# A change to a kernel

A Trainium2 kernel in Tile for eight cores. Each change is traced through the code before it is run; then its result is given, and at the end why.

## The inputs

From the reference program:

~~~python
D_MODEL = 1024
BATCH = 1
SEQ = 1024
DEPTH = 1
N_MIXERS = 2
EPS = 1e-6
GDN_QK_HEADS = 8
GDN_V_HEADS = 16
GDN_HEAD_DIM = 128
GDN_CONV = 4
GDN_CHUNK = 64
GDN_QK_W = GDN_QK_HEADS * GDN_HEAD_DIM
GDN_V_W = GDN_V_HEADS * GDN_HEAD_DIM
GDN_CONV_W = 2 * GDN_QK_W + GDN_V_W
GDN_IN = GDN_CONV_W + GDN_V_W + 2 * GDN_V_HEADS
NSA_HEADS = 16
NSA_GROUPS = 4
NSA_HPG = NSA_HEADS // NSA_GROUPS
NSA_HEAD_DIM = 64
NSA_CMP_LEN = 32
NSA_CMP_STRIDE = 16
NSA_SLC_LEN = 64
NSA_TOP_K = 8
NSA_WINDOW = 512
NSA_QBLOCK = 128
NSA_Q_W = NSA_HEADS * NSA_HEAD_DIM
NSA_KV_W = NSA_GROUPS * NSA_HEAD_DIM
NSA_IN = 2 * NSA_Q_W + 6 * NSA_KV_W + 3 * NSA_HEADS
REL_BUCKETS = 32
REL_MAX_DIST = 128
NEG_INF = -1e30
kernel_name = 'hybrid_gdn_nsa_adaln'
_drawn_inputs = setup_float32
def setup_float32(seed: int = 0) -> dict:
    key = jax.random.key(0)
    ks = jax.random.split(key, 20)
    n_a = (DEPTH + N_MIXERS - 1) // N_MIXERS
    n_b = DEPTH // N_MIXERS
    nrm = lambda k, shape, scale: jax.random.normal(k, shape, jnp.float32) * scale
    dt = jnp.exp(jax.random.uniform(ks[7], (n_a, GDN_V_HEADS), jnp.float32, math.log(1e-3), math.log(1e-1)))
    return {
        'x': nrm(ks[0], (BATCH, SEQ, D_MODEL), 1.0),
        'c': nrm(ks[1], (BATCH, D_MODEL), 1.0),
        'ada_w': nrm(ks[2], (DEPTH, D_MODEL, 3 * D_MODEL), D_MODEL ** -0.5),
        'ada_b': nrm(ks[3], (DEPTH, 3 * D_MODEL), 0.01),
        'norm_g': 1.0 + nrm(ks[4], (DEPTH, D_MODEL), 0.05),
        'gdn_w_in': nrm(ks[5], (n_a, D_MODEL, GDN_IN), D_MODEL ** -0.5),
        'gdn_conv_w': nrm(ks[6], (n_a, GDN_CONV, GDN_CONV_W), GDN_CONV ** -0.5),
        'gdn_a_log': jnp.log(jax.random.uniform(ks[8], (n_a, GDN_V_HEADS), jnp.float32, 1.0, 16.0)),
        'gdn_dt_bias': dt + jnp.log(-jnp.expm1(-dt)),
        'gdn_norm_w': 1.0 + nrm(ks[9], (n_a, GDN_HEAD_DIM), 0.05),
        'gdn_w_out': nrm(ks[10], (n_a, GDN_V_W, D_MODEL), GDN_V_W ** -0.5),
        'nsa_w_in': nrm(ks[11], (n_b, D_MODEL, NSA_IN), D_MODEL ** -0.5),
        'nsa_cmp_pos': nrm(ks[12], (n_b, 2, NSA_CMP_LEN, NSA_HEAD_DIM), 0.1),
        'nsa_cmp_w1': nrm(ks[13], (n_b, 2, NSA_CMP_LEN * NSA_HEAD_DIM, NSA_HEAD_DIM), (NSA_CMP_LEN * NSA_HEAD_DIM) ** -0.5),
        'nsa_cmp_w2': nrm(ks[14], (n_b, 2, NSA_HEAD_DIM, NSA_HEAD_DIM), NSA_HEAD_DIM ** -0.5),
        'nsa_w_out': nrm(ks[15], (n_b, NSA_Q_W, D_MODEL), NSA_Q_W ** -0.5),
        'rel_bias': nrm(ks[16], (REL_BUCKETS, NSA_HEADS), 0.5),
        'final_g': 1.0 + nrm(ks[17], (D_MODEL,), 0.05),
    }
def setup_float32(seed=0):
    import zlib
    import numpy as np
    out = dict(_drawn_inputs(seed))
    spreads = {}
    factors = {'ada_b': 5.087}
    for name, (base, spread) in spreads.items():
        noise = np.random.default_rng([zlib.crc32(name.encode()), seed]).standard_normal(out[name].shape)
        drawn = base * np.exp(spread * noise) if base else spread * noise
        out[name] = jnp.asarray(drawn.astype(out[name].dtype))
    for name, factor in factors.items():
        out[name] = (out[name] * factor).astype(out[name].dtype)
    return out
def setup_inputs():
    return {k: jnp.asarray(v).astype(jnp.bfloat16) for k, v in setup_float32(0).items()}
~~~

## The kernel

This version passes the check below.

~~~python
import concourse.bass as bass
import concourse.tile as tile
from concourse import mybir
from concourse.kernels.custom_comms.mesh import tile_mesh_allgather_device, tile_mesh_alltoall_device
BF = mybir.dt.bfloat16
F16 = mybir.dt.float16
F = mybir.dt.float32
ALU = mybir.AluOpType
AF = mybir.ActivationFunctionType
CORES = ("core_a", "core_b", "hbm")
GROUPS = [list(range(8))]
PIECES = [(0, 256), (256, 256), (512, 256), (768, 256)]
NQ = 4
EPS = 1e-6
def input_shard_spec():
    return {"ada_w": (None, None, CORES), "ada_b": (None, CORES)}
def kernel(tc, ins, outs):
    nc = tc.nc
    V, A, P, T = nc.vector, nc.scalar, nc.gpsimd, nc.tensor
    PE = []
    off = 0
    for s, n in PIECES:
        PE.append((s, n, n // 8, off))
        off += n // 8
    with (
        tc.sbuf_pool(name="const", bufs=1) as cp,
        tc.sbuf_pool(name="work", bufs=2) as wp,
        tc.psum_pool(name="ps", bufs=2) as pp,
        tc.psum_pool(name="ps1", bufs=1) as p1,
    ):
        def run(*gens):
            gens = list(gens)
            while gens:
                for g_ in list(gens):
                    if next(g_, 0) == 0:
                        gens.remove(g_)
        def chain(*gens):
            for g_ in gens:
                yield from g_
        def mmt(name="mm"):
            return pp.tile([128, 512], F, name=name, tag="mm")
        def gt(name="g"):
            return p1.tile([128, 512], F, name=name, tag="g")
        misc = p1.tile([128, 512], F, name="misc")
        def sct(w, n):
            if w == "B":
                return misc[:, 0:256]
            return p1.tile([128, n], F, name="sc" + w, tag="sc" + w)
        def ivx():
            return misc[:, 256:512]
        def tpt(name="tp"):
            return p1.tile([128, 1024], BF, name=name, tag="tp")
        def ivt(q):
            return p1.tile([128, 512], F, name="iv", tag=f"iv{q % 2}")
        x = ins["x"][0]
        st = cp.tile([19, 128], BF, name="st")
        st2 = cp.tile([25, 128], BF, name="st2")
        ada = cp.tile([128, 8, 384], BF, name="ada")
        nc.scalar.dma_start(out=ada[:], in_=ins["ada_w"][0].rearrange("(k p) c -> p k c", p=128))
        pid = nc.sync.partition_id()
        nc.scalar.dma_start(out=st[0:8, :], in_=ins["c"][0].rearrange("(k p) -> k p", p=128))
        nc.scalar.dma_start(out=st[16:19, :], in_=ins["ada_b"][0].rearrange("(k p) -> k p", p=128))
        nc.scalar.dma_start(out=st[8:16, :], in_=ins["norm_g"][0].rearrange("(k p) -> k p", p=128))
        xs = cp.tile([128, 1024], BF, name="xs")
        for (s, n, tk, o) in PE:
            nc.sync.dma_start(out=xs[o:o + tk, :], in_=x[bass.ds(pid * tk + s, tk), :])
        W = cp.tile([128, 8, 772], BF, name="W")
        win = ins["gdn_w_in"][0].rearrange("(k p) c -> p k c", p=128)
        cw = ins["gdn_conv_w"][0]
        nc.sync.dma_start(out=W[:, :, 128:256], in_=win[:, :, bass.ds(pid * 128 + 1024, 128)])
        nc.sync.dma_start(out=W[:, :, 0:128], in_=win[:, :, bass.ds(pid * 128, 128)])
        nc.sync.dma_start(out=st2[12:16, :], in_=cw[:, bass.ds(pid * 128 + 1024, 128)])
        nc.sync.dma_start(out=st2[8:12, :], in_=cw[:, bass.ds(pid * 128, 128)])
        nc.sync.dma_start(out=W[:, :, 256:512], in_=win[:, :, bass.ds(pid * 256 + 2048, 256)])
        nc.sync.dma_start(out=st2[16:20, :], in_=cw[:, bass.ds(pid * 256 + 2048, 128)])
        nc.sync.dma_start(out=st2[20:24, :], in_=cw[:, bass.ds(pid * 256 + 2176, 128)])
        nc.sync.dma_start(out=st2[24:25, :], in_=ins["gdn_norm_w"][:, :])
        nc.sync.dma_start(out=st2[0:8, :], in_=ins["final_g"][:].rearrange("(k p) -> k p", p=128))
        with nc.allow_non_contiguous_dma(reason="four columns"):
            nc.sync.dma_start(out=W[:, :, 768:770], in_=win[:, :, bass.ds(pid * 2 + 6144, 2)])
            nc.sync.dma_start(out=W[:, :, 770:772], in_=win[:, :, bass.ds(pid * 2 + 6160, 2)])
        al = cp.tile([128, 4], BF, name="al")
        nc.sync.dma_start(out=al[:, 0:2], in_=ins["gdn_a_log"][0:1, bass.ds(pid * 2, 2)].broadcast_to([128, 2]))
        nc.sync.dma_start(out=al[:, 2:4], in_=ins["gdn_dt_bias"][0:1, bass.ds(pid * 2, 2)].broadcast_to([128, 2]))
        nc.sync.dma_start(out=W[:, :, 512:768], in_=win[:, :, bass.ds(pid * 256 + 4096, 256)])
        WO = cp.tile([128, 16, 1024], BF, name="WO")
        wov = ins["gdn_w_out"][0].rearrange("(k p) c -> p k c", p=128)
        ident = cp.tile([128, 128], BF, name="ident")
        ones = cp.tile([128, 128], BF, name="ones")
        nones = cp.tile([128, 128], BF, name="nones")
        tri = cp.tile([128, 128], BF, name="tri")
        onesf = cp.tile([128, 128], F, name="onesf")
        trif = cp.tile([128, 128], F, name="trif")
        mQ = cp.tile([128, 4, 128], BF, name="mQ")
        mA = cp.tile([128, 4, 128], BF, name="mA")
        nhalf = cp.tile([128, 16], F, name="nhalf")
        V.memset(ones[:], 1.0)
        V.memset(nones[:], -1.0)
        V.memset(onesf[:], 1.0)
        V.memset(nhalf[:], -0.5)
        P.affine_select(out=ident[:], in_=ones[:], pattern=[[-1, 128]], base=0, channel_multiplier=1,
                        compare_op=ALU.is_equal, fill=0.0)
        P.affine_select(out=tri[:], in_=ones[:], pattern=[[1, 128]], base=0, channel_multiplier=-1,
                        compare_op=ALU.is_ge, fill=0.0)
        P.affine_select(out=trif[:], in_=onesf[:], pattern=[[1, 128]], base=0, channel_multiplier=-1,
                        compare_op=ALU.is_ge, fill=0.0)
        V.memset(mQ[:], 0.0)
        V.memset(mA[:], 0.0)
        P.affine_select(out=mQ[:], in_=mQ[:], pattern=[[0, 4], [1, 128]], base=0, channel_multiplier=-1,
                        compare_op=ALU.is_ge, fill=-1e30)
        P.affine_select(out=mA[:], in_=mA[:], pattern=[[0, 4], [-1, 128]], base=0, channel_multiplier=1,
                        compare_op=ALU.is_gt, fill=-1e30)
        id64 = cp.tile([128, 4, 64], F16, name="id64")
        masks = cp.tile([128, 3, 64], F16, name="masks")
        bms = []
        for w in (16, 32, 64):
            bm = wp.tile([128, 128 // w, w], BF, name=f"bm{w}", bufs=1)
            P.affine_select(out=bm[:], in_=ones[:].rearrange("p (a b) -> p a b", b=w), pattern=[[-w, 128 // w], [0, w]],
                            base=0, channel_multiplier=1, compare_op=ALU.is_ge, fill=0.0)
            P.affine_select(out=bm[:], in_=bm[:], pattern=[[w, 128 // w], [0, w]], base=w - 1,
                            channel_multiplier=-1, compare_op=ALU.is_ge, fill=0.0)
            bms.append(bm[:].rearrange("p a b -> p (a b)"))
        V.tensor_tensor(out=id64[:, 0, :], in0=ident[:, 0:64], in1=ident[:, 64:128], op=ALU.add)
        V.tensor_copy(id64[:, 1:4, :], id64[:, 0:1, :].broadcast_to([128, 3, 64]))
        for i in range(3):
            V.tensor_tensor(out=masks[:, i, :], in0=bms[i][:, 0:64], in1=bms[i][:, 64:128], op=ALU.add)
        for i in (2, 1):
            V.tensor_tensor(out=masks[:, i, :], in0=masks[:, i, :], in1=masks[:, i - 1, :], op=ALU.subtract)
        sel = cp.tile([128, 4], F, name="sel")
        V.tensor_tensor(out=sel[:], in0=ident[:, 28:32], in1=ident[:, 60:64], op=ALU.add)
        for j in (2, 3):
            V.tensor_tensor(out=sel[:], in0=sel[:], in1=ident[:, 32 * j + 28:32 * j + 32], op=ALU.add)
        tp = tpt()
        T.transpose(tp[:, 0:19], st[:], ident[0:19, 0:19])
        cs = cp.tile([128, 19], F, name="cs")
        V.tensor_copy(cs[:], tp[:, 0:19])
        ct = cp.tile([128, 8], F, name="ct")
        A.activation(ct[:], cs[:, 0:8], AF.Tanh, scale=0.5)
        cond = cp.tile([128, 8], BF, name="cond")
        V.scalar_tensor_tensor(out=cond[:], in0=ct[:], scalar=1.0, in1=cs[:, 0:8], op0=ALU.add, op1=ALU.mult)
        pm = mmt("pm")
        for j in range(3):
            for k in range(8):
                T.matmul(pm[:, j:j + 1], ada[:, k, j * 128:(j + 1) * 128], cond[:, k:k + 1],
                         start=(k == 0), stop=(k == 7))
        modl = cp.tile([128, 3], F, name="modl")
        V.scalar_tensor_tensor(out=modl[:], in0=pm[:, 0:3], scalar=0.5, in1=cs[:, 16:19], op0=ALU.mult, op1=ALU.add)
        mod8 = cp.tile([128, 8, 3], F, name="mod8")
        tile_mesh_allgather_device(tc, mod8[:], modl[:], "R p f -> S p R f", replica_groups=GROUPS)
        sqj = wp.tile([128, 1024], BF, name="sqj", bufs=1)
        xss = cp.tile([128, 1], F, name="xss")
        A.activation(sqj[:], xs[:], AF.Square, accum_out=xss[:])
        xms = cp.tile([128, 1], F, name="xms")
        V.tensor_scalar(out=xms[:], in0=xss[:], scalar1=1.0 / 1024, scalar2=EPS, op0=ALU.mult, op1=ALU.add)
        xr = cp.tile([128, 1], F, name="xr")
        P.tensor_tensor(out=xr[:], in0=xms[:], in1=nhalf[:, 0:1], op=ALU.pow)
        xn = wp.tile([128, 1024], BF, name="xn", tag="yo")
        V.tensor_scalar(out=xn[:], in0=xs[:], scalar1=xr[:], scalar2=None, op0=ALU.mult)
        modf = mod8[:].rearrange("p r j -> p (r j)")
        gs = cp.tile([128, 8], F, name="gs")
        V.scalar_tensor_tensor(out=gs[:], in0=modf[:, 8:16], scalar=1.0, in1=cs[:, 8:16], op0=ALU.add, op1=ALU.mult)
        xl = [cp.tile([128, 8, 32], BF, name=f"xl{q}") for q in range(NQ)]
        tp = tpt()
        for k in range(8):
            T.transpose(tp[:, k * 128:(k + 1) * 128], xn[:, k * 128:(k + 1) * 128], ident[:])
        pwm = mmt("pwm")
        for i in range(12):
            T.matmul(pwm[:], xn[:, 0:128], xn[:, 0:512], start=True, stop=True)
        tpq = tp[:].rearrange("p (k q t) -> p q k t", k=8, q=4)
        for q in range(NQ):
            xm = wp.tile([128, 8, 32], F, name="xm")
            V.tensor_tensor(out=xm[:], in0=tpq[:, q], in1=gs[:].unsqueeze(2).broadcast_to([128, 8, 32]), op=ALU.mult)
            V.tensor_tensor(out=xl[q][:], in0=xm[:], in1=modf[:, 0:8].unsqueeze(2).broadcast_to([128, 8, 32]), op=ALU.add)
        evall = cp.tile([128, NQ, 2048], BF, name="evall")
        ev = [evall[:, q, :].rearrange("p (r k t) -> p r k t", r=8, k=8) for q in range(NQ)]
        with tc.collective(replica_groups=GROUPS, shared_outs=[evall[:, q, :] for q in range(NQ)], sems=NQ) as cc:
            for q in range(NQ):
                cc.remote_dma_broadcast_einops(evall[:, q, :].rearrange("p (r f) -> p r f", r=8),
                                               xl[q][:].rearrange("p k t -> p (k t)"),
                                               remote_sem=cc.sems[q], repeat="R p f -> S p R f")
            for q in range(NQ):
                cc.wait_inc(cc.sems[q], 16, acquire=[evall[:, q, :]])
        for g in range(4):
            V.tensor_copy(WO[0:1, g * 4, 0:1], ev[NQ - 1][0:1, 0, 0, 0:1])
            nc.sync.dma_start(out=WO[:, g * 4:g * 4 + 4, :], in_=wov[:, g * 4:g * 4 + 4, :])
        tp = tpt()
        T.transpose(tp[:, 0:25], st2[:], ident[0:25, 0:25])
        cs2 = cp.tile([128, 25], F, name="cs2")
        V.tensor_copy(cs2[:], tp[:, 0:25])
        cd = cp.tile([128, 16, 128], BF, name="cd")
        for i in range(16):
            V.tensor_scalar(out=cd[:, i, :], in0=ident[:], scalar1=cs2[:, 8 + i:9 + i], scalar2=None, op0=ALU.mult)
        nw = cp.tile([128, 1], F, name="nw")
        V.tensor_scalar(out=nw[:], in0=cs2[:, 24:25], scalar1=0.5, scalar2=None, op0=ALU.mult)
        xT = cp.tile([128, 8, 128], BF, name="xT")
        tp = tpt()
        for k in range(8):
            T.transpose(tp[:, k * 128:(k + 1) * 128], xs[:, k * 128:(k + 1) * 128], ident[:])
        A.copy(xT[:].rearrange("p k i -> p (k i)"), tp[:])
        halo = [None]
        qkv = cp.tile([128, 4, 1024], BF, name="qkv")
        zs = cp.tile([128, 2, 1024], BF, name="zs")
        Ub, T64b = [], []
        for i in range(NQ):
            u = cp.tile([128, 4, 128], F16, name=f"U{i}")
            P.memset(u[:], 0.0)
            Ub.append(u)
            u = cp.tile([64, 4, 64], F16, name=f"T64{i}")
            P.memset(u[:], 0.0)
            T64b.append(u)
        S = []
        for h in range(2):
            s0 = wp.tile([128, 128], BF, name=f"S{h}", tag=f"S{h}")
            V.memset(s0[:], 0.0)
            S.append(s0)
        def proj(q):
            t0 = q * 256
            pre = wp.tile([128, 4, 259], BF, name="pre")
            if q == 0:
                V.memset(pre[:, :, 0:3], 0.0)
            else:
                V.tensor_copy(pre[:, :, 0:3], halo[0][:, :, 256:259])
            halo[0] = pre
            for tp2 in (0, 1, 2):
                ps = mmt("pj")
                for j in range(2):
                    t = tp2 * 2 + j
                    for k in range(8):
                        T.matmul(ps[:, j * 256:(j + 1) * 256], W[:, k, t * 128:(t + 1) * 128], ev[q][:, :, k, :],
                                 start=(k == 0), stop=(k == 7))
                if tp2 < 2:
                    o = pre[:, tp2 * 2:tp2 * 2 + 2, 3:259]
                    A.copy(o, ps[:].rearrange("p (t n) -> p t n", t=2))
                    pc = mmt("pc")
                    for j in range(2):
                        t = tp2 * 2 + j
                        for w in range(4):
                            T.matmul(pc[:, j * 256:(j + 1) * 256], cd[:, t * 4 + w, :],
                                     pre[:, t, w:w + 256], start=(w == 0), stop=(w == 3))
                    dst = qkv[:, tp2 * 2:tp2 * 2 + 2, t0:t0 + 256]
                else:
                    pc = ps
                    dst = zs[:, :, t0:t0 + 256]
                th = wp.tile([128, 512], BF, name="th")
                A.activation(th[:], pc[:], AF.Tanh, scale=0.5)
                V.scalar_tensor_tensor(out=dst, in0=th[:].rearrange("p (t n) -> p t n", t=2), scalar=1.0,
                                       in1=pc[:].rearrange("p (t n) -> p t n", t=2), op0=ALU.add, op1=ALU.mult)
                yield 1
        run(proj(0))
        run(proj(1))
        btq = []
        for q in range(NQ):
            pb = mmt("pb")
            for k in range(8):
                j = k % 4
                T.matmul(pb[32 * j:32 * j + 32, 0:256], W[:, k, 740:772], ev[q][:, :, k, :], start=(k < 4), stop=(k >= 4))
            bt = wp.tile([128, 256], F, name="bt", tag="xm")
            A.copy(bt[:], pb[:, 0:256])
            btq.append(bt)
            if q == 0:
                pba = gt("pba")
            for n in range(2):
                T.matmul(pba[:, (q * 2 + n) * 4:(q * 2 + n) * 4 + 4], bt[:, n * 128:n * 128 + 128], sel[:],
                         start=True, stop=True)
        ba = cp.tile([128, 8, 4], F, name="ba")
        V.tensor_copy(ba[:].rearrange("p n c -> p (n c)"), pba[:, 0:32])
        def sm(name, dt=F):
            return cp.tile([128, 8, 2], dt, name=name)
        def bc2(ap):
            return ap.unsqueeze(1).broadcast_to([128, 8, 2])
        beta, xa, ax, ex, lx, g = sm("beta"), sm("xa"), sm("ax"), sm("ex"), sm("lx"), sm("g")
        A.activation(beta[:], ba[:, :, 0:2], AF.Tanh, scale=0.5)
        V.tensor_scalar(out=beta[:], in0=beta[:], scalar1=0.5, scalar2=0.5, op0=ALU.mult, op1=ALU.add)
        ea = cp.tile([128, 2], F, name="ea")
        A.activation(ea[:], al[:, 0:2], AF.Exp)
        dtb = cp.tile([128, 2], F, name="dtb")
        V.tensor_copy(dtb[:], al[:, 2:4])
        V.tensor_tensor(out=xa[:], in0=ba[:, :, 2:4], in1=bc2(dtb[:]), op=ALU.add)
        A.activation(ax[:], xa[:], AF.Abs)
        A.activation(ex[:], ax[:], AF.Exp, scale=-1.0)
        A.activation(lx[:], ex[:], AF.Ln, bias=1.0)
        V.scalar_tensor_tensor(out=lx[:], in0=xa[:], scalar=0.0, in1=lx[:], op0=ALU.max, op1=ALU.add)
        V.scalar_tensor_tensor(out=g[:], in0=lx[:], scalar=-1.0, in1=bc2(ea[:]), op0=ALU.mult, op1=ALU.mult)
        gfl = g[:].rearrange("p n h -> p (n h)")
        pg = gt("pg")
        T.matmul(pg[:, 0:16], trif[:], gfl, start=True, stop=True)
        T.matmul(pg[:, 16:32], onesf[:], gfl, start=True, stop=True)
        gc = cp.tile([128, 16], F, name="gc")
        V.tensor_copy(gc[:], pg[:, 0:16])
        eg, ed, egt = sm("eg"), sm("ed"), sm("egt")
        fl = lambda t: t[:].rearrange("p n h -> p (n h)")
        A.activation(fl(eg), gc[:], AF.Exp)
        V.tensor_tensor(out=fl(ed), in0=pg[:, 16:32], in1=gc[:], op=ALU.subtract)
        A.activation(fl(ed), fl(ed), AF.Exp)
        A.activation(fl(egt), pg[:, 16:32], AF.Exp)
        R = [{} for _ in range(NQ)]
        def decays(q):
            us = slice(q * 2, q * 2 + 2)
            r = R[q]
            TG = wp.tile([128, 4, 128], F16, name="TG")
            P.tensor_tensor(out=TG[:], in0=tri[:].unsqueeze(1).broadcast_to([128, 4, 128]),
                            in1=g[:, us, :].rearrange("p n h -> p (n h)").unsqueeze(2).broadcast_to([128, 4, 128]),
                            op=ALU.mult)
            TGf = TG[:].rearrange("p u c -> p (u c)")
            pe = gt("pe")
            T.matmul(pe[:], ones[:], TGf, start=True, stop=True)
            egb = wp.tile([128, 512], BF, name="egb")
            A.activation(egb[:], pe[:], AF.Exp)
            yield 1
            pq = gt("pq")
            T.matmul(pq[:], ones[:], TGf, start=True, stop=False)
            for u in range(4):
                T.matmul(pq[:, u * 128:(u + 1) * 128], TG[:, u, :], nones[:], start=False, stop=False)
            T.matmul(pq[:], ident[:], mQ[:].rearrange("p u c -> p (u c)"), start=False, stop=True)
            DQ = wp.tile([128, 2, 2, 128], BF, name="DQ")
            A.activation(DQ[:].rearrange("p n h c -> p (n h c)"), pq[:], AF.Exp)
            yield 1
            pa = gt("pa")
            T.matmul(pa[:], nones[:], TGf, start=True, stop=False)
            for u in range(4):
                T.matmul(pa[:, u * 128:(u + 1) * 128], TG[:, u, :], ones[:], start=False, stop=False)
            T.matmul(pa[:], ident[:], mA[:].rearrange("p u c -> p (u c)"), start=False, stop=True)
            DA = wp.tile([128, 4, 128], BF, name="DA")
            A.activation(DA[:].rearrange("p u c -> p (u c)"), pa[:], AF.Exp)
            r["egb"], r["DQ"], r["DA"] = egb, DQ, DA
            yield 1
        def inv(q):
            t0 = q * 256
            r = R[q]
            egb, DQ, DA = r["egb"], r["DQ"], r["DA"]
            us = slice(q * 2, q * 2 + 2)
            ct_ = lambda name: cp.tile([128, 4, 128], BF, name=f"{name}{q}")
            sq = wp.tile([128, 2, 256], BF, name="sq")
            V.tensor_tensor(out=sq[:], in0=qkv[:, 0:2, t0:t0 + 256], in1=qkv[:, 0:2, t0:t0 + 256], op=ALU.mult)
            pG = gt("pG")
            for n in range(2):
                cs_ = slice(t0 + n * 128, t0 + (n + 1) * 128)
                T.matmul(pG[:, n * 256:(n + 1) * 256], qkv[:, 1, cs_], qkv[:, 0:2, cs_], start=True, stop=True)
            pGv = pG[:].rearrange("p (n t c) -> p n t c", n=2, t=2)
            pss = ivx()
            for t in (1, 0):
                for n in range(2):
                    T.matmul(pss[:, t * 2 + n:t * 2 + n + 1], sq[:, t, n * 128:(n + 1) * 128], ones[:, 0:1],
                             start=True, stop=True)
            ss = wp.tile([128, 4], F, name="ss")
            V.tensor_scalar(out=ss[:], in0=pss[:, 0:4], scalar1=4 * EPS, scalar2=None, op0=ALU.add)
            rk2 = wp.tile([128, 2], F, name="rk2")
            V.reciprocal(rk2[:], ss[:, 2:4])
            def bh(ap):
                return ap.unsqueeze(2).broadcast_to([128, 2, 2])
            aa = wp.tile([128, 2, 2], F, name="aa")
            V.tensor_tensor(out=aa[:], in0=beta[:, us, :], in1=bh(rk2[:]), op=ALU.mult)
            Am = wp.tile([128, 4, 128], F16, name="Am")
            for u in range(4):
                V.scalar_tensor_tensor(out=Am[:, u, :], in0=pGv[:, u // 2, 1, :], scalar=aa[:, u // 2, u % 2:u % 2 + 1],
                                       in1=DA[:, u, :], op0=ALU.mult, op1=ALU.mult)
            yield 1
            W64 = lambda name, n=1: wp.tile([128, n, 4, 64], F16, name=name, tag=f"{name}{q % 2}", bufs=1)
            HB = ((slice(0, 64), slice(0, 64)), (slice(64, 128), slice(64, 128)))
            AF_ = W64("AF")
            for rb, cb in HB:
                V.tensor_copy(AF_[rb, 0], Am[rb, :, cb])
            B = W64("B0", 3)
            mk = lambda i: masks[:, i, :].unsqueeze(1).broadcast_to([128, 4, 64])
            V.tensor_tensor(out=B[:, 0], in0=AF_[:, 0], in1=mk(0), op=ALU.mult)
            V.transpose(B[:, 2].rearrange("p u c -> p (u c)"), B[:, 0].rearrange("p u c -> p (u c)"))
            V.tensor_tensor(out=B[:, 1], in0=id64[:], in1=B[:, 0], op=ALU.subtract)
            Lo = W64("Lo", 2)
            c1 = cp.tile([128, 2], F, name=f"c1{q}")
            V.tensor_scalar(out=c1[:], in0=ss[:, 0:2], scalar1=EPS * 128, scalar2=None, op0=ALU.mult)
            rk = wp.tile([128, 2], F, name="rk")
            P.tensor_tensor(out=rk[:], in0=ss[:, 2:4], in1=nhalf[:, 0:2], op=ALU.pow)
            QKD = ct_("QKD")
            for n in range(2):
                V.tensor_tensor(out=QKD[:, n * 2:n * 2 + 2, :],
                                in0=pGv[:, n, 0, :].unsqueeze(1).broadcast_to([128, 2, 128]),
                                in1=DQ[:, n, :, :], op=ALU.mult)
            tp = tpt()
            for n in range(2):
                for t in range(3):
                    T.transpose(tp[:, (n * 3 + t) * 128:(n * 3 + t + 1) * 128],
                                qkv[:, 1 + t, t0 + n * 128:t0 + (n + 1) * 128], ident[:])
            KV = wp.tile([128, 2, 3, 128], BF, name="KV")
            A.copy(KV[:].rearrange("p n t c -> p (n t c)"), tp[:, 0:768])
            sV = wp.tile([128, 2, 2], F, name="sV")
            sW = wp.tile([128, 2, 2], F, name="sW")
            V.scalar_tensor_tensor(out=sW[:], in0=aa[:], scalar=-1.0, in1=eg[:, us, :], op0=ALU.mult, op1=ALU.mult)
            V.scalar_tensor_tensor(out=sV[:], in0=beta[:, us, :], scalar=0.5, in1=bh(rk[:]), op0=ALU.mult, op1=ALU.mult)
            yield 1
            Vb, Kd, QdT = ct_("Vb"), ct_("Kd"), ct_("QdT")
            Kw = wp.tile([128, 4, 128], BF, name="Kw")
            for n in range(2):
                for h in range(2):
                    u = n * 2 + h
                    V.tensor_scalar(out=Kw[:, u, :], in0=KV[:, n, 0, :], scalar1=sW[:, n, h:h + 1], scalar2=None, op0=ALU.mult)
                    V.tensor_scalar(out=Kd[:, u, :], in0=KV[:, n, 0, :], scalar1=ed[:, q * 2 + n, h:h + 1], scalar2=None,
                                    op0=ALU.mult)
                    V.tensor_scalar(out=Vb[:, u, :], in0=KV[:, n, 1 + h, :], scalar1=sV[:, n, h:h + 1], scalar2=None,
                                    op0=ALU.mult)
                V.tensor_tensor(out=QdT[:, n * 2:n * 2 + 2, :],
                                in0=qkv[:, 0, t0 + n * 128:t0 + (n + 1) * 128].unsqueeze(1).broadcast_to([128, 2, 128]),
                                in1=egb[:, n * 256:(n + 1) * 256].rearrange("p (h c) -> p h c", h=2), op=ALU.mult)
            r.update(QKD=QKD, QdT=QdT, Vb=Vb, Kd=Kd, c1=c1)
            for i in (0, 1):
                V.tensor_tensor(out=Lo[:, i], in0=AF_[:, 0], in1=mk(1 + i), op=ALU.mult)
            U, T64 = Ub[q], T64b[q]
            v4 = lambda ap: ap.rearrange("p (w u c) -> p w u c", u=4, c=64)
            def mm64(out, lhsT, rhs):
                for u in range(4):
                    for rb, _ in HB:
                        T.matmul(out[rb, u, :], lhsT[rb, u, :], rhs[rb, u, :], start=True, stop=True)
            yield 1
            p = v4(ivt(q)[:])
            mm64(p[:, 0], B[:, 2], B[:, 0])
            mm64(p[:, 1], B[:, 0], B[:, 2])
            B1 = W64("B1", 3)
            A.copy(B1[:, 0], p[:, 0])
            V.tensor_copy(B1[:, 2], p[:, 1])
            yield 1
            p = v4(ivt(q)[:])
            px = v4(ivx())
            mm64(px[:, 0], B1[:, 2], B[:, 1])
            mm64(p[:, 0], B1[:, 2], B1[:, 0])
            mm64(p[:, 1], B1[:, 0], B1[:, 2])
            B2 = W64("B2", 3)
            V.tensor_tensor(out=B2[:, 1], in0=px[:, 0], in1=B[:, 1], op=ALU.add)
            A.copy(B2[:, 0:3:2], p)
            yield 1
            p = v4(ivt(q)[:])
            mm64(p[:, 0], B2[:, 2], B2[:, 1])
            mm64(p[:, 1], B2[:, 0], B2[:, 2])
            B3 = W64("B3", 3)
            V.tensor_tensor(out=B3[:, 1], in0=p[:, 0], in1=B2[:, 1], op=ALU.add)
            A.copy(B3[:, 2], p[:, 1])
            yield 1
            p = v4(ivt(q)[:])
            mm64(p[:, 0], B3[:, 2], B3[:, 1])
            SU = W64("SU0", 2)
            V.tensor_tensor(out=SU[:, 0], in0=p[:, 0], in1=B3[:, 1], op=ALU.add)
            V.transpose(SU[:, 1].rearrange("p u c -> p (u c)"), SU[:, 0].rearrange("p u c -> p (u c)"))
            for i in (0, 1):
                yield 1
                p = v4(ivt(q)[:])
                mm64(p[:, 0], Lo[:, i], SU[:, 1])
                Z = W64("Z")
                V.tensor_tensor(out=Z[:, 0], in0=id64[:], in1=p[:, 0], op=ALU.subtract)
                yield 1
                p = v4(ivt(q)[:])
                if i == 0:
                    mm64(p[:, 0], Z[:, 0], SU[:, 0])
                    mm64(p[:, 1], SU[:, 0], Z[:, 0])
                    SU1 = W64("SU1", 2)
                    A.copy(SU1[:, 0], p[:, 0])
                    V.tensor_copy(SU1[:, 1], p[:, 1])
                    SU = SU1
                else:
                    mm64(p[:, 1], SU[:, 0], Z[:, 0])
                    for u in range(4):
                        T.matmul(p[0:64, 0, u, :], Z[0:64, 0, u, :], SU[0:64, 0, u, :], start=True, stop=True)
                    V.tensor_copy(U[64:128, :, 64:128], p[64:128, 1])
                    A.copy(U[0:64, :, 0:64], p[0:64, 1])
                    A.copy(T64[:], p[0:64, 0])
            yield 1
            p2 = ivt(q)
            p2v = p2[0:64, 0:256].rearrange("p (u c) -> p u c", u=4)
            for u in range(4):
                T.matmul(p2v[:, u, :], Am[64:128, u, 0:64], U[64:128, u, 64:128], start=True, stop=True)
            X2 = wp.tile([64, 4, 64], F16, name="X2")
            A.copy(X2[:], p2v)
            yield 1
            p3 = ivt(q)
            p3v = p3[0:64, 0:256].rearrange("p (u c) -> p u c", u=4)
            for u in range(4):
                T.matmul(p3v[:, u, :], T64[:, u, :], X2[:, u, :], start=True, stop=True)
            V.tensor_scalar(out=U[0:64, :, 64:128], in0=p3v, scalar1=-1.0, scalar2=None, op0=ALU.mult)
            r["U"] = U
            yield 1
            pw = gt("pw")
            for u in range(4):
                T.matmul(pw[:, u * 128:(u + 1) * 128], Kw[:, u, :], U[:, u, :], start=True, stop=True)
            wT = ct_("wT")
            A.copy(wT[:].rearrange("p u c -> p (u c)"), pw[:])
            r["wT"] = wT
            yield 1
        def scan(q):
            r, og = R[q], ogs[q]
            for n in range(2):
                ch = q * 2 + n
                pvs = sct("A", 512)
                pv, psn = pvs[:, 0:256], pvs[:, 256:512]
                for h in range(2):
                    u = n * 2 + h
                    T.matmul(pv[:, h * 128:(h + 1) * 128], r["U"][:, u, :], r["Vb"][:, u, :], start=True, stop=False)
                    T.matmul(pv[:, h * 128:(h + 1) * 128], r["wT"][:, u, :], S[h][:], start=False, stop=True)
                vn = wp.tile([128, 2, 128], BF, name="vn")
                A.copy(vn[:].rearrange("p h c -> p (h c)"), pv)
                po = sct("B", 256)
                pov = po.rearrange("p (h c) -> p h c", h=2)
                for h in range(2):
                    u = n * 2 + h
                    T.matmul(pov[:, h, :], r["QdT"][:, u, :], S[h][:], start=True, stop=False)
                    T.matmul(pov[:, h, :], r["QKD"][:, u, :], vn[:, h, :], start=False, stop=True)
                if ch < 7:
                    for h in range(2):
                        T.matmul(psn[:, h * 128:(h + 1) * 128], r["Kd"][:, n * 2 + h, :], vn[:, h, :],
                                 start=True, stop=True)
                        sn = wp.tile([128, 128], BF, name=f"S{h}", tag=f"S{h}")
                        V.scalar_tensor_tensor(out=sn[:], in0=S[h][:], scalar=egt[:, ch, h:h + 1],
                                               in1=psn[:, h * 128:(h + 1) * 128], op0=ALU.mult, op1=ALU.add)
                        S[h] = sn
                yield 1
                oss = wp.tile([128, 2], F, name="oss")
                jk = wp.tile([128, 128], BF, name="jk")
                for h in range(2):
                    A.activation(jk[:], pov[:, h, :], AF.Square, accum_out=oss[:, h:h + 1])
                orr = wp.tile([128, 2], F, name="orr")
                V.tensor_scalar(out=orr[:], in0=oss[:], scalar1=1.0 / 128, scalar2=r["c1"][:, n:n + 1], op0=ALU.mult,
                                op1=ALU.add)
                P.tensor_tensor(out=orr[:], in0=orr[:], in1=nhalf[:, 0:2], op=ALU.pow)
                yield 1
                ogt = wp.tile([128, 2, 128], BF, name="ogt")
                for h in range(2):
                    A.activation(ogt[:, h, :], pov[:, h, :], AF.Copy, scale=orr[:, h:h + 1])
                tp = tpt()
                for h in range(2):
                    T.transpose(tp[:, h * 128:(h + 1) * 128], ogt[:, h, :], ident[:])
                for h in range(2):
                    V.scalar_tensor_tensor(out=og[:, n * 4:n * 4 + 4, h, :],
                                           in0=tp[:, h * 128:(h + 1) * 128].rearrange("p (d t) -> p d t", d=4), scalar=nw[:],
                                           in1=zs[:, h, ch * 128:ch * 128 + 128].rearrange("p (d t) -> p d t", d=4),
                                           op0=ALU.mult, op1=ALU.mult)
                yield 1
        oas = {}
        def exchange(pi):
            og = ogs[pi]
            s, ln, tk, o = PE[pi]
            oa = cp.tile([128, 8, 2, tk], BF, name=f"oa{pi}")
            tile_mesh_alltoall_device(tc, oa[:].rearrange("p r h t -> p r (h t)"), og[:].rearrange("p r h t -> p r (h t)"),
                                      replica_groups=GROUPS, stream="tokens")
            oas[pi] = oa
        def out_piece(pi):
            s, ln, tk, o = PE[pi]
            oa = oas[pi]
            py = mmt("py")
            pyv = py[:, 0:8 * tk].rearrange("p (m t) -> p m t", m=8)
            for m in range(8):
                for k in range(16):
                    T.matmul(pyv[:, m, :], WO[:, k, m * 128:(m + 1) * 128], oa[:, k // 2, k % 2, :],
                             start=(k == 0), stop=(k == 15))
            yield 1
            x1 = wp.tile([128, 8, tk], F, name="x1")
            V.tensor_tensor(out=x1[:], in0=pyv, in1=modf[:, 16:24].unsqueeze(2).broadcast_to([128, 8, tk]), op=ALU.mult)
            V.tensor_tensor(out=x1[:], in0=x1[:], in1=xT[:, :, o:o + tk], op=ALU.add)
            sq = wp.tile([128, 8, tk], BF, name="sqx")
            A.activation(sq[:], x1[:], AF.Square)
            ps = mmt("pso")
            for m in range(8):
                T.matmul(ps[0:tk, 0:1], sq[:, m, :], ones[:, 0:1], start=(m == 0), stop=(m == 7))
            rr = wp.tile([tk, 1], F, name="rr")
            V.tensor_scalar(out=rr[:], in0=ps[0:tk, 0:1], scalar1=1.0 / 1024, scalar2=EPS, op0=ALU.mult, op1=ALU.add)
            P.tensor_tensor(out=rr[:], in0=rr[:], in1=nhalf[0:tk, 0:1], op=ALU.pow)
            xo = wp.tile([128, 8, tk], BF, name="xo")
            V.tensor_tensor(out=xo[:], in0=x1[:], in1=cs2[:, 0:8].unsqueeze(2).broadcast_to([128, 8, tk]), op=ALU.mult)
            yield 1
            tp = tpt()
            for m in range(8):
                T.transpose(tp[0:tk, m * 128:(m + 1) * 128], xo[:, m, :], ident[:])
            yo = wp.tile([tk, 1024], BF, name="yo", tag="yo")
            A.activation(yo[:, 0:512], tp[0:tk, 0:512], AF.Copy, scale=rr[:])
            V.tensor_scalar(out=yo[:, 512:1024], in0=tp[0:tk, 512:1024], scalar1=rr[:], scalar2=None, op0=ALU.mult)
            ya = evall[0:tk].rearrange("p q f -> p (q f)").rearrange("p (r f) -> p r f", r=8)
            tile_mesh_allgather_device(tc, ya, yo[:], "R p f -> S p R f", replica_groups=GROUPS, stream="rows")
            nc.sync.dma_start(out=outs[0][0, s:s + ln, :].rearrange("(r t) c -> t r c", r=8), in_=ya)
        ogs = [cp.tile([128, 8, 2, tk], BF, name=f"og{i}") for i, (s, ln, tk, o) in enumerate(PE)]
        run(decays(0), decays(1))
        run(inv(0), inv(1))
        run(proj(2))
        run(proj(3), decays(2), decays(3))
        run(scan(0), inv(2), inv(3))
        exchange(0)
        run(scan(1))
        exchange(1)
        run(out_piece(0))
        run(scan(2))
        exchange(2)
        run(out_piece(1))
        run(scan(3))
        exchange(3)
        run(out_piece(2))
        run(out_piece(3))
~~~

## The check

Each version is built for the chip and then run in the instruction-level simulator with its race detector on. The run must end, and the outputs must be finite and agree with the reference within bounds. A version can fail by a data race, a semaphore race, a deadlock, NaN or inf, wrong values, a read of memory that it has not written, or a refusal by the build. The simulator fills memory that was never written with NaN and refuses most reads of bytes that still belong to an earlier tile. Tile gives a tile its slot at its first write; tiles of one tag take their slots in the order in which the code first writes them, while other ready work may be reordered; a deadlock over slots is found when the kernel is built.

## Change 1, to the kernel above

~~~diff
--- before.py
+++ after.py
@@ -221,46 +221,49 @@
             else:
                 V.tensor_copy(pre[:, :, 0:3], halo[0][:, :, 256:259])
             halo[0] = pre
-            for tp2 in (0, 1, 2):
+            def mm_w(tp2):
                 ps = mmt("pj")
                 for j in range(2):
                     t = tp2 * 2 + j
                     for k in range(8):
                         T.matmul(ps[:, j * 256:(j + 1) * 256], W[:, k, t * 128:(t + 1) * 128], ev[q][:, :, k, :],
                                  start=(k == 0), stop=(k == 7))
-                if tp2 < 2:
-                    o = pre[:, tp2 * 2:tp2 * 2 + 2, 3:259]
-                    A.copy(o, ps[:].rearrange("p (t n) -> p t n", t=2))
-                    pc = mmt("pc")
-                    for j in range(2):
-                        t = tp2 * 2 + j
-                        for w in range(4):
-                            T.matmul(pc[:, j * 256:(j + 1) * 256], cd[:, t * 4 + w, :],
-                                     pre[:, t, w:w + 256], start=(w == 0), stop=(w == 3))
-                    dst = qkv[:, tp2 * 2:tp2 * 2 + 2, t0:t0 + 256]
-                else:
-                    pc = ps
-                    dst = zs[:, :, t0:t0 + 256]
+                return ps
+            def silu(ps, dst):
                 th = wp.tile([128, 512], BF, name="th")
-                A.activation(th[:], pc[:], AF.Tanh, scale=0.5)
+                A.activation(th[:], ps[:], AF.Tanh, scale=0.5)
                 V.scalar_tensor_tensor(out=dst, in0=th[:].rearrange("p (t n) -> p t n", t=2), scalar=1.0,
-                                       in1=pc[:].rearrange("p (t n) -> p t n", t=2), op0=ALU.add, op1=ALU.mult)
-                yield 1
+                                       in1=ps[:].rearrange("p (t n) -> p t n", t=2), op0=ALU.add, op1=ALU.mult)
+            def conv(tp2):
+                pc = mmt("pc")
+                for j in range(2):
+                    t = tp2 * 2 + j
+                    for w in range(4):
+                        T.matmul(pc[:, j * 256:(j + 1) * 256], cd[:, t * 4 + w, :], pre[:, t, w:w + 256],
+                                 start=(w == 0), stop=(w == 3))
+                silu(pc, qkv[:, tp2 * 2:tp2 * 2 + 2, t0:t0 + 256])
+            for tp2 in range(2):
+                ps = mm_w(tp2)
+                A.copy(pre[:, tp2 * 2:tp2 * 2 + 2, 3:259], ps[:].rearrange("p (t n) -> p t n", t=2))
+                yield 1
+            for tp2 in range(2):
+                conv(tp2)
+                yield 1
+            silu(mm_w(2), zs[:, :, t0:t0 + 256])
+            yield 1
         run(proj(0))
-        run(proj(1))
-        btq = []
-        for q in range(NQ):
-            pb = mmt("pb")
-            for k in range(8):
-                j = k % 4
-                T.matmul(pb[32 * j:32 * j + 32, 0:256], W[:, k, 740:772], ev[q][:, :, k, :], start=(k < 4), stop=(k >= 4))
-            bt = wp.tile([128, 256], F, name="bt", tag="xm")
-            A.copy(bt[:], pb[:, 0:256])
-            btq.append(bt)
-            if q == 0:
-                pba = gt("pba")
-            for n in range(2):
-                T.matmul(pba[:, (q * 2 + n) * 4:(q * 2 + n) * 4 + 4], bt[:, n * 128:n * 128 + 128], sel[:],
+        pba = gt("pba")
+        for h in range(2):
+            pb = ivt(h)
+            for q in (2 * h, 2 * h + 1):
+                for k in range(8):
+                    j = k % 4
+                    T.matmul(pb[32 * j:32 * j + 32, (q % 2) * 256:(q % 2) * 256 + 256], W[:, k, 740:772], ev[q][:, :, k, :],
+                             start=(k < 4), stop=(k >= 4))
+            bt = wp.tile([128, 512], F, name="bt", bufs=1)
+            A.copy(bt[:], pb[:])
+            for n in range(4):
+                T.matmul(pba[:, (h * 4 + n) * 4:(h * 4 + n) * 4 + 4], bt[:, n * 128:n * 128 + 128], sel[:],
                          start=True, stop=True)
         ba = cp.tile([128, 8, 4], F, name="ba")
         V.tensor_copy(ba[:].rearrange("p n c -> p (n c)"), pba[:, 0:32])
@@ -276,8 +279,8 @@
         dtb = cp.tile([128, 2], F, name="dtb")
         V.tensor_copy(dtb[:], al[:, 2:4])
         V.tensor_tensor(out=xa[:], in0=ba[:, :, 2:4], in1=bc2(dtb[:]), op=ALU.add)
-        A.activation(ax[:], xa[:], AF.Abs)
-        A.activation(ex[:], ax[:], AF.Exp, scale=-1.0)
+        V.scalar_tensor_tensor(out=ax[:], in0=xa[:], scalar=-1.0, in1=xa[:], op0=ALU.mult, op1=ALU.min)
+        A.activation(ex[:], ax[:], AF.Exp)
         A.activation(lx[:], ex[:], AF.Ln, bias=1.0)
         V.scalar_tensor_tensor(out=lx[:], in0=xa[:], scalar=0.0, in1=lx[:], op0=ALU.max, op1=ALU.add)
         V.scalar_tensor_tensor(out=g[:], in0=lx[:], scalar=-1.0, in1=bc2(ea[:]), op0=ALU.mult, op1=ALU.mult)
@@ -304,24 +307,24 @@
             TGf = TG[:].rearrange("p u c -> p (u c)")
             pe = gt("pe")
             T.matmul(pe[:], ones[:], TGf, start=True, stop=True)
-            egb = wp.tile([128, 512], BF, name="egb")
-            A.activation(egb[:], pe[:], AF.Exp)
+            st_ = (lambda i: ada[:].rearrange("p k c -> p (k c)")[:, ((q - 2) * 3 + i) * 512:((q - 2) * 3 + i + 1) * 512]) if q >= 2 else (
+                lambda i: cp.tile([128, 512], BF, name=f"dec{q}{i}")[:])
+            egb, DQ, DA = st_(0), st_(1), st_(2)
+            A.activation(egb, pe[:], AF.Exp)
             yield 1
             pq = gt("pq")
             T.matmul(pq[:], ones[:], TGf, start=True, stop=False)
             for u in range(4):
                 T.matmul(pq[:, u * 128:(u + 1) * 128], TG[:, u, :], nones[:], start=False, stop=False)
             T.matmul(pq[:], ident[:], mQ[:].rearrange("p u c -> p (u c)"), start=False, stop=True)
-            DQ = wp.tile([128, 2, 2, 128], BF, name="DQ")
-            A.activation(DQ[:].rearrange("p n h c -> p (n h c)"), pq[:], AF.Exp)
+            A.activation(DQ, pq[:], AF.Exp)
             yield 1
             pa = gt("pa")
             T.matmul(pa[:], nones[:], TGf, start=True, stop=False)
             for u in range(4):
                 T.matmul(pa[:, u * 128:(u + 1) * 128], TG[:, u, :], ones[:], start=False, stop=False)
             T.matmul(pa[:], ident[:], mA[:].rearrange("p u c -> p (u c)"), start=False, stop=True)
-            DA = wp.tile([128, 4, 128], BF, name="DA")
-            A.activation(DA[:].rearrange("p u c -> p (u c)"), pa[:], AF.Exp)
+            A.activation(DA, pa[:], AF.Exp)
             r["egb"], r["DQ"], r["DA"] = egb, DQ, DA
             yield 1
         def inv(q):
@@ -353,7 +356,7 @@
             Am = wp.tile([128, 4, 128], F16, name="Am")
             for u in range(4):
                 V.scalar_tensor_tensor(out=Am[:, u, :], in0=pGv[:, u // 2, 1, :], scalar=aa[:, u // 2, u % 2:u % 2 + 1],
-                                       in1=DA[:, u, :], op0=ALU.mult, op1=ALU.mult)
+                                       in1=DA[:, u * 128:u * 128 + 128], op0=ALU.mult, op1=ALU.mult)
             yield 1
             W64 = lambda name, n=1: wp.tile([128, n, 4, 64], F16, name=name, tag=f"{name}{q % 2}", bufs=1)
             HB = ((slice(0, 64), slice(0, 64)), (slice(64, 128), slice(64, 128)))
@@ -374,7 +377,7 @@
             for n in range(2):
                 V.tensor_tensor(out=QKD[:, n * 2:n * 2 + 2, :],
                                 in0=pGv[:, n, 0, :].unsqueeze(1).broadcast_to([128, 2, 128]),
-                                in1=DQ[:, n, :, :], op=ALU.mult)
+                                in1=DQ[:, n * 256:n * 256 + 256].rearrange("p (h c) -> p h c", h=2), op=ALU.mult)
             tp = tpt()
             for n in range(2):
                 for t in range(3):
@@ -393,10 +396,9 @@
                 for h in range(2):
                     u = n * 2 + h
                     V.tensor_scalar(out=Kw[:, u, :], in0=KV[:, n, 0, :], scalar1=sW[:, n, h:h + 1], scalar2=None, op0=ALU.mult)
-                    V.tensor_scalar(out=Kd[:, u, :], in0=KV[:, n, 0, :], scalar1=ed[:, q * 2 + n, h:h + 1], scalar2=None,
+                    P.tensor_scalar(out=Kd[:, u, :], in0=KV[:, n, 0, :], scalar1=ed[:, q * 2 + n, h:h + 1], scalar2=None,
                                     op0=ALU.mult)
-                    V.tensor_scalar(out=Vb[:, u, :], in0=KV[:, n, 1 + h, :], scalar1=sV[:, n, h:h + 1], scalar2=None,
-                                    op0=ALU.mult)
+                    A.activation(Vb[:, u, :], KV[:, n, 1 + h, :], AF.Copy, scale=sV[:, n, h:h + 1])
                 V.tensor_tensor(out=QdT[:, n * 2:n * 2 + 2, :],
                                 in0=qkv[:, 0, t0 + n * 128:t0 + (n + 1) * 128].unsqueeze(1).broadcast_to([128, 2, 128]),
                                 in1=egb[:, n * 256:(n + 1) * 256].rearrange("p (h c) -> p h c", h=2), op=ALU.mult)
@@ -475,7 +477,7 @@
             V.tensor_scalar(out=U[0:64, :, 64:128], in0=p3v, scalar1=-1.0, scalar2=None, op0=ALU.mult)
             r["U"] = U
             yield 1
-            pw = gt("pw")
+            pw = ivt(q)
             for u in range(4):
                 T.matmul(pw[:, u * 128:(u + 1) * 128], Kw[:, u, :], U[:, u, :], start=True, stop=True)
             wT = ct_("wT")
@@ -572,19 +574,21 @@
             tile_mesh_allgather_device(tc, ya, yo[:], "R p f -> S p R f", replica_groups=GROUPS, stream="rows")
             nc.sync.dma_start(out=outs[0][0, s:s + ln, :].rearrange("(r t) c -> t r c", r=8), in_=ya)
         ogs = [cp.tile([128, 8, 2, tk], BF, name=f"og{i}") for i, (s, ln, tk, o) in enumerate(PE)]
-        run(decays(0), decays(1))
+        run(decays(0))
+        run(proj(1))
+        run(chain(decays(1), decays(2), decays(3)))
         run(inv(0), inv(1))
         run(proj(2))
-        run(proj(3), decays(2), decays(3))
+        run(proj(3))
         run(scan(0), inv(2), inv(3))
         exchange(0)
         run(scan(1))
         exchange(1)
-        run(out_piece(0))
         run(scan(2))
         exchange(2)
-        run(out_piece(1))
+        run(out_piece(0))
         run(scan(3))
         exchange(3)
+        run(out_piece(1))
         run(out_piece(2))
         run(out_piece(3))
~~~

### Trace

1. Hunks in order.
- `proj` is split into `mm_w`, `conv` and `silu`; tags `mm` (2 PSUM banks), `pre` and `th` stay.
- The beta/decay projection uses `ivt(h)` (tags iv0, iv1), two quarters per bank, and `bt` becomes [128,512] F with bufs=1. `run(proj(1))` moves later.
- `Abs` becomes a minimum on VectorE.
- `decays` stores egb, DQ and DA in `dec{q}{i}` tiles (q<2) or in `ada` (q>=2), as flat access patterns, and the indexing in `inv` follows.
- `Kd` goes to GpSimd, `Vb` to ScalarE.
- `pw` moves from tag g to iv{q%2}.
- The run order changes, `out_piece` calls included.

2. `proj`, first trip. `pre[:, :, 0:3]` is memset, then tp2=0 copies `ps` into `pre[:, 0:2, 3:259]` and tp2=1 into `pre[:, 2:4, 3:259]`. `conv(0)` reads `pre[:, t, w:w + 256]` for t=0,1 and w=0..3, so columns 0 to 258, all written. `conv(1)` reads t=2,3, written by the second copy. `mm_w(2)` covers W columns 512..767 and writes `zs` through `silu`. Tiles of tag mm come in the order pj0, pj1, pc0, pc1, pj2. Third tile pc0 needs pj0's slot, freed by the first `A.copy`, on which pc0 depends anyway. Fourth needs pj1's copy, and fifth needs the `silu` of pc0. No cycle arises.

3. The halo. `run(proj(0))` is exhausted before `proj(1)` starts, so `halo[0][:, :, 256:259]` reads four planes that both copies filled. `proj(2)` takes the first `pre` slot after proj(0)'s convolutions and proj(1)'s halo copy, both emitted earlier. The last trip, proj(3), is the same with the other slot.

4. `pb` in an iv bank. For h=0 the loop takes q=0 (columns 0:256), then q=1 (256:512). In each, k=0..3 start quadrants j=0..3 and k=4..7 accumulate into the same quadrants. Could q=1's start damage q=0? The Trainium skill's PSUM page says a first matmul clears bits, not data, over the bank in the written quadrants. q=0's eight matmuls precede q=1's in program order, and the language keeps two same-bank TensorE instructions in queue order, so q=0's sums are complete and only bits are lost. `A.copy(bt[:], pb[:])` reads 4 x 32 partitions and 512 columns, every one written.

5. `pba` indexing. h=1, n=3 writes columns 28:32 from `bt[:, 384:512]`, tokens of q=3's second half, which is chunk 7. The old index was (q*2+n)*4 = 28. h=0, n=2 gives chunk 2, which is q=1, n=0. Equal. Each output is a lone start/stop matmul. `bt` with one slot: h=1's copy waits for h=0's four matmuls, which depend on nothing later. The order on tag g is pba, pg, pe; `ba` is copied from pba and `pg` is read into `gc`, `ed` and `egt` before pe takes the slot. Nothing there waits on a later user.

6. The minimum. `(xa * -1) min xa` is -|xa|, and `AF.Exp` without the scale gives exp(-|xa|), as before. Both inputs start at partition 0 in SBUF. The values are unchanged.

7. `ada` reused. Size is 8*384 = 3072 columns. q=2, i=0 gives 0:512; q=3, i=2 gives 5*512 = 2560:3072, exactly the end. Could an Exp overwrite weights still needed? The only reader of `ada` is the `pm` matmul loop, issued long before; Tile's access history orders the ScalarE write after those TensorE reads. In addition `g` depends on `ev`, which depends on `modl`, which reads `pm`. The data chain itself closes it.

8. The dec tiles. Names `dec00` to `dec12` are distinct, so six slots of 1 KiB in a bufs=1 pool do not collide. The handle is dropped after `[:]`, just as with `ivt(q)[:]`; a release depends on all accessors. The flat layout is u*128+c with u=n*2+h: `DA[:, u * 128:u * 128 + 128]` is [128,128] against `pGv[:, u // 2, 1, :]`, and `DQ[:, n * 256:...]` viewed as (h c) is [128,2,128]. `egb` was flat already. Shapes agree.

9. Space. The dec tiles add 6 KiB, the removed work tiles free 2 x 3 x 1 KiB, and `bt` adds 2 KiB. The printed tiles add up to roughly 190 KiB, well under about 208 KiB; what the collective helpers allocate is not printed, and growth is small. PSUM stays at mm 2, g, misc, scA, tp, iv0, iv1: eight banks.

10. `decays` early for all q. `TG` has two slots: decays(2) waits for decays(0)'s matmuls, all emitted before. The g bank alternates pe, pq, pa, each freed by its own Exp. `decays(3)` ends before `inv(0)`, and its results lie in private bytes until `inv(3)`.

11. New engines. `P.tensor_scalar` reads `KV` and `ed`, both SBUF, and writes `Kd` in SBUF; GpSimd touches no PSUM. The GPSIMD page warns that consecutive Pool instructions are no barrier between cores, but here each partition reads only itself, and `KV` comes from ScalarE with a Tile wait. `A.activation(Vb..., AF.Copy, scale=sV[...])` uses a [128,1] pointer scale, which the ScalarE page allows. `sV` is written in the previous stage of `inv`.

12. `pw` on iv. In `inv(q)` p3 is read by `V.tensor_scalar` into `U[0:64, :, 64:128]`, and pw's matmuls read `U`, so p3's release precedes pw naturally. inv(0) uses iv0 and inv(1) iv1; inv(2) reuses iv0 after `wT` is copied. As for pG on tag g: inv(1)'s pG needs inv(0)'s QKD, emitted after inv(1)'s `Am` on VectorE. Does that lock? QKD depends only on pG and `DQ`, both ready, and ready work may be moved ahead. This interleaving itself is not altered by the change, and g has one user fewer.

13. Tail. `exchange(2)` now precedes `out_piece(0)`, and `exchange(3)` precedes `out_piece(1)`. Each `oa{pi}` has its own slot, and `oas[0]` is set before `out_piece(0)` runs. `ya` overwrites `evall`, last read by proj(3), which is earlier still in the new order. Between pieces, the store from `ya` must end before the next gather on every peer; that handshake lies in `tile_mesh_allgather_device`, not printed. All cores run the same order on streams tokens and rows. No cross-order wait between the two streams appears.

14. Weighing. No index, slot or operand fault was found. The riskiest new access is the Exp into `ada`, closed by the dependence of `g` on `ev`, `mod8` and `pm`; next is the shared pb bank, closed by queue order. What remains uncertain is the scheduler's slot order and the unseen helpers. The forecast is that the version passes.

Verdict before the run: it passes the check (chance of passing: 87 in 100).

### Result

The version passed the check.

## Why change 1 passed

A near version deadlocked:

~~~text
concourse.bass_interp.DeadlockException: Deadlock detected!
Tile TG_635 (needed by I-636, InstTensorTensor from kernel.py::304) is waiting for a slot of tag 'TG' (without tag= or offset=, a tile's tag is its name) of pool 'work' (bufs=2); all of that tag's slots are held by TG_622, TG_630.
If the tiles on a line above must be live at the same time, raise bufs= for their tag or give some of them another tag.
Core 0, ins I-638, InstMatmult from kernel.py::309 deadlocked waiting for instruction I-636, InstTensorTensor from kernel.py::304 to complete in instruction I-638
[cut]
~~~

From that version to this one:

~~~diff
--- before.py
+++ after.py
@@ -577,5 +577,5 @@
         run(decays(0))
         run(proj(1))
-        run(decays(1), decays(2), decays(3))
+        run(chain(decays(1), decays(2), decays(3)))
         run(inv(0), inv(1))
         run(proj(2))
~~~

The riskiest place is tag `TG`. `wp` has `bufs=2`, and every `decays(q)` writes `TG` in its first stage but still reads it in its last, in the `pa` matmuls.

The near version ran `run(decays(1), decays(2), decays(3))`, which steps all three in turn. Two first stages take both slots, and the third waits: the message names `TG_635` waiting while `TG_622` and `TG_630` hold the tag, and matmul I-638 (decays(3)'s `pe`, line 309) waiting for I-636.

Reordering cannot rescue it. Tag `g` has one slot and its tiles are first written in code order, so decays(1)'s `pq` comes after decays(3)'s `pe`, which needs the third `TG`. That `TG` needs a slot freed only after decays(1)'s `pq` and `pa`.

Here `chain(decays(1), decays(2), decays(3))` emits all of one before the next, so each slot's last reader precedes its next writer. The earlier kernel interleaved at most two: `run(decays(0), decays(1))` and `run(proj(3), decays(2), decays(3))`.

The rule, tag slots plus first-write order, comes from the checker's stated rules and the message. The deadlock is found at build, so no program reaches a chip.

The trace in hindsight. The forecast was right. Step 10 decided it: "`TG` has two slots: decays(2) waits for decays(0)'s matmuls, all emitted before". That is true, but it tests only that pair; decays(3) reuses decays(1)'s slot, and the trace never names `chain`, the line that places decays(1)'s `pa` readers ahead of it. Recounted: `ada` has 3072 columns, the dec tiles take 6 KiB, and the PSUM tags take 8 banks.

Step 13 rested on the unprinted `tile_mesh_allgather_device`, and step 9's total left out what helpers allocate. The pass settles both doubts for the simulator, and step 12's question about `pG` and `QKD` too; nothing is shown for the chip.

To carry over. When generators that keep a tile live across yields are regrouped, count how many hold that tag at once against its `bufs`, and check whether a one-slot tag in the same stages fixes their order.
